# A change to a kernel

A Trainium2 kernel in Tile. Each change is traced through the code before it is run; then its result is given, and at the end why.

## The inputs

From the reference program:

~~~python
D_MODEL = 1024
BATCH = 1
SEQ = 256
DEPTH = 2
HEAD_DIM = 64
ATTN_HEADS = 8
ATTN_WIDTH = ATTN_HEADS * HEAD_DIM
GLA_HEADS = 4
GLA_DK = 64
GLA_DV = 128
GLA_K_WIDTH = GLA_HEADS * GLA_DK
GLA_V_WIDTH = GLA_HEADS * GLA_DV
GLA_GATE_RANK = 16
GLA_TAU = 16.0
GLA_CHUNK = 64
MIX_WIDTH = ATTN_WIDTH + GLA_V_WIDTH
IN_WIDTH = 3 * ATTN_WIDTH + 2 * GLA_K_WIDTH + 2 * GLA_V_WIDTH + GLA_GATE_RANK
D_FF = -(-8 * D_MODEL // (3 * 256)) * 256
ROPE_THETA = 500000.0
ROPE_DIM = HEAD_DIM // 4
DILATED_PATTERNS = ((128, 1), (512, 4), (2048, 16))
N_PATTERNS = len(DILATED_PATTERNS)
N_KEYS = DILATED_PATTERNS[0][0] // DILATED_PATTERNS[0][1] + 1
Q_BLOCK = 128
RMS_EPS = 1e-6
kernel_name = "hymba_dilated_gla_hybrid"
F32 = jnp.float32
_drawn_inputs = setup_inputs
def setup_inputs(seed: int = 0) -> dict:
    key = jax.random.key(seed)
    ks = jax.random.split(key, 16)
    L, D = DEPTH, D_MODEL
    def nrm(k, shape, fan_in):
        return jax.random.normal(k, shape, F32) * (fan_in ** -0.5)
    def gain(k, shape):
        return 1.0 + 0.05 * jax.random.normal(k, shape, F32)
    return {
        "x": jax.random.normal(ks[0], (BATCH, SEQ, D), F32),
        "mix_pre_norm": gain(ks[1], (L, D)),
        "mix_post_norm": gain(ks[2], (L, D)),
        "ffn_pre_norm": gain(ks[3], (L, D)),
        "ffn_post_norm": gain(ks[4], (L, D)),
        "w_in": nrm(ks[5], (L, D, IN_WIDTH), D),
        "gla_w_gate_up": nrm(ks[6], (L, GLA_GATE_RANK, GLA_K_WIDTH), GLA_GATE_RANK),
        "gla_b_gate": 0.1 * jax.random.normal(ks[7], (L, GLA_K_WIDTH), F32),
        "gla_out_norm": gain(ks[8], (L, GLA_V_WIDTH)),
        "attn_out_norm": gain(ks[9], (L, ATTN_WIDTH)),
        "w_out": nrm(ks[10], (L, MIX_WIDTH, D), MIX_WIDTH),
        "w_gate": nrm(ks[11], (L, D, D_FF), D),
        "w_up": nrm(ks[12], (L, D, D_FF), D),
        "w_down": nrm(ks[13], (L, D_FF, D), D_FF),
    }
def setup_inputs(seed=0):
    import zlib
    import numpy as np
    out = dict(_drawn_inputs(seed))
    spreads = {}
    factors = {}
    for name, (base, spread) in spreads.items():
        noise = np.random.default_rng([zlib.crc32(name.encode()), seed]).standard_normal(out[name].shape)
        drawn = base * np.exp(spread * noise) if base else spread * noise
        out[name] = __import__('jax').numpy.asarray(drawn.astype(out[name].dtype))
    for name, factor in factors.items():
        out[name] = (out[name] * factor).astype(out[name].dtype)
    return out
~~~

## The kernel

This version passes the check below.

~~~python
import math
from contextlib import ExitStack
import numpy as np
import concourse.bacc as bacc
import concourse.bass as bass
import concourse.tile as tile
from concourse import mybir
from concourse._compat import with_exitstack
from concourse.bass_utils import run_bass_kernel_spmd
from concourse.masks import make_identity
F32 = mybir.dt.float32
R32 = mybir.dt.float32r
I32 = mybir.dt.int32
AF = mybir.ActivationFunctionType
ALU = mybir.AluOpType
PSUM = bass.MemoryType.PSUM
P = 128
S = 256
D = 1024
L = 2
H = 8
HD = 64
AW = 512
GH = 4
GDK = 64
GDV = 128
RANK = 16
CH = 64
IN_W = 3088
DFF = 2816
ROPE = 16
TAU = 16.0
EPS = 1e-6
NEG = -1e30
LEVELS = (16, 8, 4, 2, 1)
FF_CHUNKS = (512, 512, 512, 512, 384, 384)
AHEAD = 6
LOAD_STEPS = 5
NW = 9
NRAW = 3
NWARM = 6
UNITS0 = [(n, j) for n in ("gqk", "aq", "ak", "gr", "gv", "av") for j in range(2)]
UNITS1 = [("gqk", 0), ("aq", 0), ("gqk", 1), ("aq", 1)] + UNITS0[4:]
DELAY = {
    "pre_tp": 1, "post_var": 2, "post_add": 1,
    "gla_tp": 1, "gla_z": 2, "gla_ls": 2, "gla_dve": 1, "gla_gram": 1,
    "go_mm": 1, "go_sq": 1, "go_var": 2, "go_r": 1, "go_tp": 1,
    "gate1": 2, "gate2": 1, "gate3": 1,
    "rope": 1, "rope_tp": 2, "score0": 1, "score_sm": 1, "prob_tp": 3, "group": 2,
    "ao_mm": 1, "ao_n": 1, "ao_sq": 1, "ao_var": 1, "ao_r": 1, "ao_tp": 1,
    "hid_tp": 2, "hid_tp_late": 17,
}
class Pacer:
    def __init__(self):
        self.now = 0
        self.tasks = []
        self.pumps = []
    def spawn(self, gen, delay=0):
        if delay > 0:
            self.tasks.append([self.now + delay, len(self.tasks), gen])
        else:
            self._advance(gen)
    def _advance(self, gen):
        for d in gen:
            if d > 0:
                self.tasks.append([self.now + d, len(self.tasks), gen])
                return
    def step(self):
        self.now += 1
        due = [t for t in self.tasks if t[0] <= self.now]
        self.tasks = [t for t in self.tasks if t[0] > self.now]
        for t in sorted(due, key=lambda t: (t[0], t[1])):
            self._advance(t[2])
        for p in self.pumps:
            p()
@with_exitstack
def trunk(ctx: ExitStack, tc: tile.TileContext, io: dict):
    nc = tc.nc
    const = ctx.enter_context(tc.tile_pool(name="const", bufs=1))
    wpool = ctx.enter_context(tc.tile_pool(name="wpool", bufs=NW))
    sb = ctx.enter_context(tc.tile_pool(name="sb", bufs=2))
    ps = ctx.enter_context(tc.tile_pool(name="ps", bufs=2, space=PSUM))
    ctx.enter_context(tc.manual_schedule())
    pace = Pacer()
    def bank(tag, name):
        return ps.tile([P, 512], F32, tag=tag, bufs={"mm": 2, "tp": 2, "ac": 4}[tag], name=name)
    def t2(name):
        return sb.tile([P, 512], F32, tag="t2", bufs=5, name=name)
    def small(name, n=1):
        return sb.tile([P, n], F32, tag="small", bufs=20, name=name)
    queue = []
    def add(key, srcs, rows, n):
        step = max(1, 1056 // n)
        for k0 in range(0, rows, step):
            queue.append((key, k0, min(step, rows - k0), n, srcs))
    for l in range(L):
        w_in, w_out = io["w_in"][l], io["w_out"][l]
        add((l, "gqk"), [w_in[:, 1536:2048], w_in[:, 3072:3088]], 8, 528)
        for name, c0 in (("aq", 0), ("ak", 512), ("gr", 2560), ("gv", 2048), ("av", 1024)):
            add((l, name), [w_in[:, c0:c0 + 512]], 8, 512)
        add((l, "wo_g"), [w_out[512:1024, :]], 4, 1024)
        add((l, "wo_a"), [w_out[0:512, :]], 4, 1024)
        f0 = 0
        for c, fw in enumerate(FF_CHUNKS):
            add((l, "gate", c), [io["w_gate"][l][:, f0:f0 + fw]], 8, fw)
            add((l, "up", c), [io["w_up"][l][:, f0:f0 + fw]], 8, fw)
            if c:
                add((l, "down", c - 1), [io["w_down"][l][f0 - FF_CHUNKS[c - 1]:f0, :]],
                    FF_CHUNKS[c - 1] // P, 1024)
            f0 += fw
        last = len(FF_CHUNKS) - 1
        add((l, "down", last), [io["w_down"][l][f0 - FF_CHUNKS[last]:f0, :]],
            FF_CHUNKS[last] // P, 1024)
    where = {}
    for i, q in enumerate(queue):
        where.setdefault(q[0], []).append(i)
    raws, parts, issued = [], [], []
    uses = [0] * len(queue)
    freed = [None] * len(queue)
    front = [0]
    def load_next():
        key, k0, kk, n, srcs = queue[len(raws)]
        raw = wpool.tile([P, kk, n], F32, tag="raw", bufs=NRAW, name="raw")
        c0 = 0
        for src in srcs:
            w = src.shape[1]
            nc.sync.dma_start(raw[:, :, c0:c0 + w],
                              src[k0 * P:(k0 + kk) * P, :].rearrange("(k p) n -> p k n", p=P))
            c0 += w
        raws.append(raw)
        issued.append(pace.now)
    def split_next():
        key, k0, kk, n, srcs = queue[len(parts)]
        raw = raws[len(parts)]
        hi = wpool.tile([P, kk, n], R32, tag="wh", name="wh")
        lo = wpool.tile([P, kk, n], R32, tag="wl", name="wl")
        nc.scalar.activation(hi, raw, AF.Copy)
        nc.vector.tensor_tensor(lo, raw, hi.bitcast(F32), op=ALU.subtract)
        parts.append((hi, lo))
    def can_split():
        i = len(parts)
        if i >= len(queue) or i >= len(raws):
            return False
        if pace.now - issued[i] < LOAD_STEPS:
            return False
        return i < NW or (freed[i - NW] is not None and freed[i - NW] < pace.now)
    def pump():
        if can_split() and len(parts) <= front[0] + AHEAD:
            split_next()
        while len(raws) < len(queue) and len(raws) < len(parts) + NRAW:
            load_next()
    def need(i):
        front[0] = max(front[0], i)
        while len(parts) <= i:
            if len(raws) <= i:
                load_next()
            split_next()
        return parts[i]
    def project(key, xt, outs, first=True, last=True, col_outer=False):
        idx = where[key]
        steps = []
        for i in idx:
            _, k0, kk, n, _ = queue[i]
            for k in range(kk):
                for o in range(len(outs)):
                    steps.append((o if col_outer else 0, i, k0, k, o))
        if col_outer:
            steps.sort()
        nk = sum(queue[i][2] for i in idx)
        cols, c = [], 0
        for o in outs:
            cols.append(slice(c, c + o.shape[-1]))
            c += o.shape[-1]
        left = {i: queue[i][2] * len(outs) for i in idx}
        for _, i, k0, k, o in steps:
            hi, lo = need(i)
            xh, xl = xt[k0 + k]
            w_h, w_l = hi[:, k, cols[o]], lo[:, k, cols[o]]
            f = first and k0 + k == 0
            e = last and k0 + k == nk - 1
            nc.tensor.matmul(outs[o], xh, w_h, start=f, stop=False)
            nc.tensor.matmul(outs[o], xh, w_l, start=False, stop=False)
            nc.tensor.matmul(outs[o], xl, w_h, start=False, stop=e)
            left[i] -= 1
            if left[i] == 0:
                uses[i] += 1
                if uses[i] == 2:
                    freed[i] = pace.now
            if outs[o].shape[-1] > 300 or o % 2:
                yield
    def gain(src, n, tag, bufs, eng=None):
        t = sb.tile([P, n], F32, tag=tag, bufs=bufs, name=tag)
        (eng or nc.sync).dma_start(t, bass.AP(tensor=src.tensor, offset=src.offset,
                                              ap=[[0, P], [1, n]]))
        return t
    gains = []
    for l in range(L):
        gains += [io["mix_pre_norm"][l], io["mix_post_norm"][l],
                  io["ffn_pre_norm"][l], io["ffn_post_norm"][l]]
    gtiles = {}
    def load_gain(i):
        if i < len(gains):
            gtiles[i] = gain(gains[i], D, "gain", 2)
    def rstd_of(parts_, n):
        v = small("var", n)
        if len(parts_) == 1:
            nc.vector.tensor_scalar(v, parts_[0], EPS, None, op0=ALU.add)
        else:
            nc.vector.scalar_tensor_tensor(v, parts_[0], EPS, parts_[1], op0=ALU.add, op1=ALU.add)
        r = small("rstd", n)
        nc.gpsimd.tensor_tensor(r, v, nhalf[:, :n], op=ALU.pow)
        return r
    def transpose_pe(src, t0, m, name):
        tp = bank("tp", f"tp_{name}")
        for i in range(m):
            nc.tensor.transpose(tp[:, i * P:(i + 1) * P],
                                src[:, (t0 + i) * P:(t0 + i + 1) * P], ident)
        return tp.rearrange("p (k t) -> p k t", t=P)[:, :m, :]
    def split_x(tv, m, j, name):
        hi = sb.tile([P, 4, P], R32, tag=f"xt{j}", bufs=6, name=f"xh_{name}")
        lo = sb.tile([P, 4, P], R32, tag=f"xt{j}", bufs=6, name=f"xl_{name}")
        nc.scalar.activation(hi[:, :m, :], tv, AF.Copy)
        nc.vector.tensor_tensor(lo[:, :m, :], tv, hi[:, :m, :].bitcast(F32), op=ALU.subtract)
        return [(hi[:, i, :], lo[:, i, :]) for i in range(m)]
    def pre_norm(j, gi, out):
        g = gtiles[gi]
        hx = sb.tile([P, D], F32, tag="wide", bufs=2, name="hx")
        xt = []
        tvs = []
        for i in range(2):
            c = slice(i * 512, (i + 1) * 512)
            nc.vector.tensor_tensor(hx[:, c], h[j][:, c], g[:, c], op=ALU.mult)
        for i in range(2):
            yield DELAY["pre_tp"] if i == 0 else 0
            tvs.append(transpose_pe(hx, 4 * i, 4, "x"))
            xt += split_x(tvs[i], 4, j, "x")
        if j == 1 and gi:
            load_gain(gi + 2)
        ms = small("ms")
        nc.scalar.activation(hx, h[j], AF.Square, scale=1.0 / 32.0, accum_out=ms)
        out[j] = (xt, rstd_of([ms], 1))
    def post_norm(j, banks, gi, then):
        g = gtiles[gi]
        ms, ts = [], []
        for i in range(2):
            t = t2("pn")
            junk = t2("sq")
            m = small("msh")
            nc.scalar.activation(junk, banks[i], AF.Square, scale=1.0 / 32.0, accum_out=m)
            nc.vector.tensor_tensor(t, banks[i], g[:, i * 512:(i + 1) * 512], op=ALU.mult)
            ms.append(m)
            ts.append(t)
        yield DELAY["post_var"]
        r = rstd_of(ms, 1)
        yield DELAY["post_add"]
        for i in range(2):
            c = slice(i * 512, (i + 1) * 512)
            nc.vector.scalar_tensor_tensor(h[j][:, c], ts[i], r, h[j][:, c],
                                           op0=ALU.mult, op1=ALU.add)
            if then is None:
                nc.sync.dma_start(io["out"][0, j * P:(j + 1) * P, c], h[j][:, c])
        if j == 1:
            load_gain(gi + 2)
        if then is not None:
            yield from then
    def mixer(l, xin, xout):
        gi = 4 * l
        st = [dict() for _ in range(2)]
        mixed = [[None] * 8 for _ in range(2)]
        gup = sb.tile([RANK + 1, 256], F32, tag="gup", bufs=1, name="gup")
        g_attn = g_gla = None
        def row_gains():
            nonlocal g_gla
            nc.sync.dma_start(gup[0:RANK, :], io["gla_w_gate_up"][l])
            nc.sync.dma_start(gup[RANK:RANK + 1, :], io["gla_b_gate"][l:l + 1, :])
            g_gla = gain(io["gla_out_norm"][l], AW, "ghead", 1)
        def attn_gain():
            nonlocal g_attn
            g_attn = gain(io["attn_out_norm"][l], AW, "ghead", 1)
        def copy_out(src, j, t):
            nc.scalar.activation(t, src, AF.Copy, scale=xin[j][1])
            return t
        def rows(hd):
            return slice((hd % 2) * GDK, (hd % 2 + 1) * GDK)
        def col(hd, t0):
            return (hd // 2) * P + t0
        def gla(j, qk):
            s = st[j]
            qks = sb.tile([P, 529], F32, tag="qks", bufs=1, name="qks")
            nc.gpsimd.memset(qks[:, 528:529], 1.0)
            for i in range(2):
                copy_out(qk[i][:, :264], j, qks[:, i * 264:(i + 1) * 264])
            yield DELAY["gla_tp"]
            ltp = bank("tp", "ltp")
            nc.tensor.transpose(ltp[0:RANK + 1, 0:P], qks[:, 512:529], ident)
            lowt = sb.tile([RANK + 1, P], F32, tag="lowt", bufs=2, name="lowt")
            nc.vector.tensor_copy(lowt, ltp[0:RANK + 1, 0:P])
            tp = bank("tp", "tp_gqk")
            for i, c in enumerate((2, 3, 0, 1)):
                nc.tensor.transpose(tp[:, i * P:(i + 1) * P], qks[:, c * P:(c + 1) * P], ident)
            kq = sb.tile([P, 512], F32, tag="kq", bufs=2, name="kq")
            nc.vector.tensor_copy(kq[:, 0:256], tp[:, 0:256])
            nc.scalar.activation(kq[:, 256:512], tp[:, 256:512], AF.Copy, scale=GDK ** -0.5)
            yield DELAY["gla_z"]
            zb = bank("tp", "z")
            for p in range(2):
                nc.tensor.matmul(zb[:, p * P:(p + 1) * P], gup[:, p * P:(p + 1) * P], lowt,
                                 start=True, stop=True)
            z = zb[:, 0:256]
            e = sb.tile([P, 256], F32, tag="lsig", bufs=1, name="lsig")
            nc.scalar.activation(e, z, AF.Abs)
            nc.scalar.activation(e, e, AF.Exp, scale=-1.0)
            nc.scalar.activation(e, e, AF.Ln, bias=1.0)
            yield DELAY["gla_ls"]
            nc.vector.scalar_tensor_tensor(e, z, 0.0, e, op0=ALU.min, op1=ALU.subtract)
            b = sb.tile([P, 256], F32, tag="decay", bufs=1, name="decay")
            nc.vector.tensor_tensor_scan(b, scanm, e, 0.0, op0=ALU.mult, op1=ALU.add)
            b3 = b.rearrange("p (a t) -> p a t", t=P)
            exs = [sb.tile([P, 4, 256], F32, tag="wide", bufs=2, name=f"ex{i}") for i in range(2)]
            def ex(i):
                return exs[i // 4][:, i % 4, :]
            order = (32,) + LEVELS
            for i, ll in enumerate(order):
                bv = b.rearrange("p (n w l) -> p n w l", w=2, l=ll)
                ev = ex(i).rearrange("p (n w l) -> p n w l", w=2, l=ll)
                n = 256 // (2 * ll)
                ref = bv[:, :, 0, ll - 1:ll].to_broadcast([P, n, ll])
                nc.vector.tensor_tensor(ev[:, :, 0, :], ref, bv[:, :, 0, :], op=ALU.subtract)
                nc.vector.tensor_tensor(ev[:, :, 1, :], bv[:, :, 1, :], ref, op=ALU.subtract)
                if i % 2:
                    yield DELAY["gla_dve"]
                if i == 3:
                    nc.scalar.activation(exs[0], exs[0], AF.Exp, scale=1.0 / TAU)
            e64 = ex(6).rearrange("p (a t) -> p a t", t=P)
            bl0 = b3[:, :, CH - 1:CH]
            bl1 = b3[:, :, P - 1:P]
            nc.vector.tensor_tensor(e64[:, :, 0:CH], bl0.to_broadcast([P, 2, CH]),
                                    b3[:, :, 0:CH], op=ALU.subtract)
            nc.vector.tensor_copy(e64[:, :, CH:P], b3[:, :, CH:P])
            xa = ex(7).rearrange("p (a t) -> p a t", t=P)
            if j == 0:
                nc.vector.tensor_tensor(xa[:, :, 0:CH], e64[:, :, 0:CH],
                                        bl1.to_broadcast([P, 2, CH]), op=ALU.add)
                nc.vector.tensor_tensor(xa[:, :, CH:P], bl1.to_broadcast([P, 2, CH]),
                                        b3[:, :, CH:P], op=ALU.subtract)
            else:
                nc.vector.tensor_copy(xa[:, :, 0:CH], b3[:, :, 0:CH])
                nc.vector.tensor_tensor(xa[:, :, CH:P], b3[:, :, CH:P],
                                        bl0.to_broadcast([P, 2, CH]), op=ALU.add)
            nc.scalar.activation(exs[1], exs[1], AF.Exp, scale=1.0 / TAU)
            yield DELAY["gla_dve"]
            for i, ll in enumerate(order + (64,)):
                n = 256 // (2 * ll)
                mixv = bass.AP(tensor=kq.tensor, offset=kq.offset,
                               ap=[kq.ap[0], [2 * ll, n], [256 + ll, 2], [1, ll]])
                ev = ex(i).rearrange("p (n w l) -> p n w l", w=2, l=ll)
                nc.vector.tensor_tensor(ev, ev, mixv, op=ALU.mult)
                if i % 2:
                    yield DELAY["gla_dve"]
            half = kq[:, 0:256] if j == 0 else kq[:, 256:512]
            cross = sb.tile([P, 256], F32, tag=f"cross{j}", bufs=1, name=f"cross{j}")
            nc.vector.tensor_tensor(cross, half, ex(7), op=ALU.mult)
            s["cross"] = cross
            yield DELAY["gla_gram"]
            nlev = len(LEVELS) + 1
            fine = [bank("ac", f"fine{r}") for r in range(2)]
            for i in range(nlev):
                for hd in range(GH):
                    r = rows(hd)
                    o0 = i * 64 + (hd // 2) * 32
                    for g in range(4):
                        cc = col(hd, 32 * g)
                        if i < len(LEVELS):
                            lt = ex(1 + i)[r, cc:cc + 32]
                            rt = lt
                        else:
                            lt = kq[r, cc:cc + 32]
                            rt = kq[r, 256 + cc:256 + cc + 32]
                        nc.tensor.matmul(fine[hd % 2][32 * g:32 * g + 32, o0:o0 + 32],
                                         lt, rt, start=True, stop=True)
            coarse = [bank("ac", f"coarse{r}") for r in range(2)]
            for hd in range(GH):
                r = rows(hd)
                cc = col(hd, 0)
                dst = coarse[hd % 2]
                p = hd // 2
                nc.tensor.matmul(dst[0:64, p * 64:(p + 1) * 64], ex(6)[r, cc:cc + 64],
                                 ex(6)[r, cc + 64:cc + 128], start=True, stop=True)
                for g in range(2):
                    nc.tensor.matmul(dst[64 * g:64 * g + 32, 128 + p * 32:160 + p * 32],
                                     ex(0)[r, cc + 64 * g:cc + 64 * g + 32],
                                     ex(0)[r, cc + 64 * g + 32:cc + 64 * g + 64],
                                     start=True, stop=True)
                if j == 1:
                    nc.tensor.matmul(dst[:, 256 + p * P:256 + (p + 1) * P],
                                     st[0]["cross"][r, cc:cc + P], cross[r, cc:cc + P],
                                     start=True, stop=True)
            pt = gla_pt[j].rearrange("p (b a) t -> p a b t", a=2)
            dg = sb.tile([P, 2, 2, 32], F32, tag="dg", bufs=1, name="dg")
            nc.gpsimd.memset(dg, 0.0)
            if j == 1:
                s["pab"] = sb.tile([P, GH, P], F32, tag="pab", bufs=1, name="pab")
                pab = s["pab"].rearrange("p (b a) t -> p a b t", a=2)
            for r in range(2):
                for i in range(nlev):
                    nc.vector.copy_predicated(
                        dg[:, r, :, :], gmask[:, i:i + 1, :].to_broadcast([P, 2, 32]),
                        fine[r][:, i * 64:(i + 1) * 64].rearrange("p (b t) -> p b t", t=32))
                yield DELAY["gla_dve"]
                nc.scalar.activation(pt[0:64, r, :, 64:128],
                                     coarse[r][0:64, 0:128].rearrange("p (b t) -> p b t", t=64),
                                     AF.Copy)
                for g in range(2):
                    q = slice(64 * g, 64 * g + 32)
                    nc.scalar.activation(
                        pt[q, r, :, 64 * g + 32:64 * g + 64],
                        coarse[r][q, 128:192].rearrange("p (b t) -> p b t", t=32), AF.Copy)
                if j == 1:
                    nc.scalar.activation(
                        pab[:, r, :, :],
                        coarse[r][:, 256:512].rearrange("p (b t) -> p b t", t=P), AF.Copy)
            yield DELAY["gla_dve"]
            for g in range(4):
                q = slice(32 * g, 32 * g + 32)
                nc.scalar.activation(pt[q, :, :, q], dg[q, :, :, :], AF.Copy)
        def gla_out(j, gv):
            s = st[j]
            t = sb.tile([P, 512], F32, tag="gv", bufs=2, name="gv")
            s["gv"] = copy_out(gv, j, t)
            yield DELAY["go_mm"]
            ob = bank("ac", "gla_o")
            for hd in range(GH):
                c = slice(hd * GDV, (hd + 1) * GDV)
                if j == 1:
                    nc.tensor.matmul(ob[:, c], s["pab"][:, hd, :], st[0]["gv"][:, c],
                                     start=True, stop=False)
                nc.tensor.matmul(ob[:, c], gla_pt[j][:, hd, :], s["gv"][:, c],
                                 start=(j == 0), stop=True)
            yield DELAY["go_sq"]
            sq = t2("gsq")
            ms = small("gms", GH)
            for hd in range(GH):
                c = slice(hd * GDV, (hd + 1) * GDV)
                nc.scalar.activation(sq[:, c], ob[:, c], AF.Square, scale=GDV ** -0.5,
                                     accum_out=ms[:, hd:hd + 1])
            on = t2("gon")
            nc.vector.tensor_tensor(on, ob, s["gate"], op=ALU.mult)
            yield DELAY["go_var"]
            r = rstd_of([ms], GH)
            yield DELAY["go_r"]
            nc.vector.tensor_tensor(on.rearrange("p (a t) -> p a t", t=GDV),
                                    on.rearrange("p (a t) -> p a t", t=GDV),
                                    r[:, :, None].to_broadcast([P, GH, GDV]), op=ALU.mult)
            yield DELAY["go_tp"]
            mixed[j][4:8] = split_x(transpose_pe(on, 0, 4, "g"), 4, j, "g")
        def gate_of(j, gr):
            x = copy_out(gr, j, t2("grs"))
            e = sb.tile([P, 512], F32, tag="gate", bufs=2, name="gate")
            st[j]["gate"] = e
            nc.scalar.activation(e, x, AF.Abs)
            nc.scalar.activation(e, e, AF.Exp, scale=-1.0)
            nc.scalar.activation(e, e, AF.Ln, bias=1.0)
            yield DELAY["gate1"]
            nc.vector.scalar_tensor_tensor(e, x, 0.0, e, op0=ALU.min, op1=ALU.subtract)
            nc.vector.tensor_tensor(x, x, g_gla, op=ALU.mult)
            if j == 1:
                attn_gain()
            yield DELAY["gate2"]
            nc.scalar.activation(e, e, AF.Exp)
            yield DELAY["gate3"]
            nc.vector.tensor_tensor(e, e, x, op=ALU.mult)
        kt = sb.tile([P, 4, 2 * P], F32, tag="kt", bufs=1, name="kt")
        def roped_t(j, src, dst):
            t = copy_out(src, j, t2("qk_sb"))
            v = t.rearrange("p (a d) -> p a d", d=HD)
            cs = rope[:, j, 0:1, :].to_broadcast([P, H, ROPE])
            sn0 = rope[:, j, 1:2, 0:8].to_broadcast([P, H, 8])
            sn1 = rope[:, j, 1:2, 8:16].to_broadcast([P, H, 8])
            a = sb.tile([P, H, ROPE], F32, tag="ra", bufs=1, name="ra")
            c = sb.tile([P, H, ROPE], F32, tag="rc", bufs=1, name="rc")
            yield DELAY["rope"]
            nc.vector.tensor_tensor(a, v[:, :, 0:ROPE], cs, op=ALU.mult)
            nc.vector.tensor_tensor(c[:, :, 0:8], v[:, :, 8:16], sn0, op=ALU.mult)
            nc.vector.tensor_tensor(c[:, :, 8:16], v[:, :, 0:8], sn1, op=ALU.mult)
            nc.vector.tensor_tensor(v[:, :, 0:ROPE], a, c, op=ALU.add)
            yield DELAY["rope_tp"]
            tv = transpose_pe(t, 0, 4, "heads")
            nc.scalar.activation(dst, tv, AF.Copy)
        def attn_q(j, src):
            qt = sb.tile([P, 4, P], F32, tag="qt", bufs=2, name="qt")
            st[j]["qt"] = qt
            yield from roped_t(j, src, qt)
        def attn_k(j, src):
            s = st[j]
            yield from roped_t(j, src, kt[:, :, j * P:(j + 1) * P])
            yield DELAY["score0"]
            nk = P * (j + 1)
            per = 512 // nk
            lc = logc[:, 0, :] if j == 0 else logc[:, 1:3, :].rearrange("p a t -> p (a t)")
            nm = small("nmax", H)
            rs = small("rsum", H)
            s["rs"] = rs
            s["pts"] = {}
            groups = [[q + r for q in range(0, H, 2)][i:i + per]
                      for i in range(0, H // 2, per) for r in range(2)]
            def one_group(gi, heads):
                sc = bank("ac", "score")
                for i, hd in enumerate(heads):
                    r = slice((hd % 2) * HD, (hd % 2 + 1) * HD)
                    nc.tensor.matmul(sc[:, i * nk:(i + 1) * nk], s["qt"][r, hd // 2, :],
                                     kt[r, hd // 2, 0:nk], start=True, stop=True)
                pr = sb.tile([P, 512], F32, tag="prob", bufs=2, name="prob")
                yield DELAY["score_sm"]
                for i, hd in enumerate(heads):
                    c = slice(i * nk, (i + 1) * nk)
                    one = slice(hd, hd + 1)
                    nc.vector.tensor_tensor_reduce(pr[:, c], sc[:, c], lc, -HD ** -0.5, -4.0 * NEG,
                                                   ALU.add, ALU.min, nm[:, one])
                    nc.scalar.activation(pr[:, c], pr[:, c], AF.Exp, bias=nm[:, one], scale=-1.0,
                                         accum_out=rs[:, one])
                yield DELAY["prob_tp"]
                tp = bank("tp", "tp_prob")
                for i in range(4):
                    nc.tensor.transpose(tp[:, i * P:(i + 1) * P], pr[:, i * P:(i + 1) * P], ident)
                pt = sb.tile([P, 512], F32, tag="ptile", bufs=6, name="ptile")
                if gi % 2:
                    nc.vector.tensor_copy(pt, tp)
                else:
                    nc.scalar.activation(pt, tp, AF.Copy)
                for i, hd in enumerate(heads):
                    s["pts"][hd] = (pt, i * (j + 1))
            for gi, heads in enumerate(groups):
                pace.spawn(one_group(gi, heads))
                yield DELAY["group"]
        def attn_v(j, src):
            s = st[j]
            t = sb.tile([P, 512], F32, tag="av", bufs=2, name="av")
            s["av"] = copy_out(src, j, t)
            yield DELAY["ao_mm"]
            ob = bank("ac", "att_o")
            nb = j + 1
            for hd in range(H):
                pt, i = s["pts"][hd]
                c = slice(hd * HD, (hd + 1) * HD)
                for m in range(nb):
                    nc.tensor.matmul(ob[:, c], pt[:, (i + m) * P:(i + m + 1) * P],
                                     st[m]["av"][:, c], start=(m == 0), stop=(m == nb - 1))
            ri = small("rinv", H)
            nc.vector.reciprocal(ri, s["rs"])
            yield DELAY["ao_n"]
            on = t2("aon")
            nc.vector.tensor_tensor(on.rearrange("p (a t) -> p a t", t=HD),
                                    ob.rearrange("p (a t) -> p a t", t=HD),
                                    ri[:, :, None].to_broadcast([P, H, HD]), op=ALU.mult)
            yield DELAY["ao_sq"]
            sq = t2("asq")
            ms = small("ams")
            nc.scalar.activation(sq, on, AF.Square, scale=AW ** -0.5, accum_out=ms)
            yield DELAY["ao_var"]
            r = rstd_of([ms], 1)
            yield DELAY["ao_r"]
            nc.vector.scalar_tensor_tensor(on, on, r, g_attn, op0=ALU.mult, op1=ALU.mult)
            yield DELAY["ao_tp"]
            mixed[j][0:4] = split_x(transpose_pe(on, 0, 4, "a"), 4, j, "a")
        task = {"gqk": gla, "aq": attn_q, "ak": attn_k, "gr": gate_of, "gv": gla_out, "av": attn_v}
        def unit(name, j):
            while xin[j] is None:
                yield
            if name == "gqk":
                outs = [bank("mm", "gqk0"), bank("ac", "gqk1")]
                yield from project((l, name), xin[j][0], [o[:, :264] for o in outs])
                pace.spawn(gla(j, outs))
            else:
                pb = bank("mm", name)
                yield from project((l, name), xin[j][0], [pb])
                pace.spawn(task[name](j, pb))
        nc.scalar.preload_act_table_set("natural_log_exp_and_others")
        order = UNITS0 if l == 0 else UNITS1
        for n, (name, j) in enumerate(order):
            if n == 1:
                row_gains()
            yield from unit(name, j)
        for j in range(2):
            bk = [bank("ac", f"wo{i}") for i in range(2)]
            for part, lo in (("wo_g", 4), ("wo_a", 0)):
                while mixed[j][lo] is None:
                    yield
                yield from project((l, part), mixed[j][lo:lo + 4], bk, first=(lo == 4),
                                   last=(lo == 0))
            pace.spawn(post_norm(j, bk, gi + 1, pre_norm(j, gi + 2, xout)))
    def ffn(l, xin, xout):
        gi = 4 * l + 3
        nch = len(FF_CHUNKS)
        acc = [None, None]
        hid = {}
        nc.scalar.preload_act_table(AF.Silu)
        sgs = {}
        def gate(c, j):
            while xin[j] is None:
                yield
            fw = FF_CHUNKS[c]
            gb = bank("mm", "gate_ps")
            yield from project((l, "gate", c), xin[j][0], [gb[:, :fw]])
            sgs[j] = t2("sg")
            nc.scalar.activation(sgs[j][:, :fw], gb[:, :fw], AF.Silu, scale=xin[j][1])
        def up(c, j):
            fw = FF_CHUNKS[c]
            ub = bank("mm", "up_ps")
            yield from project((l, "up", c), xin[j][0], [ub[:, :fw]])
            pace.spawn(hidden(c, j, ub[:, :fw], sgs[j]))
        def hidden(c, j, ub, sg):
            m = FF_CHUNKS[c] // P
            nc.vector.scalar_tensor_tensor(sg[:, :m * P], ub, xin[j][1], sg[:, :m * P],
                                           op0=ALU.mult, op1=ALU.mult)
            yield DELAY["hid_tp"] if c in (0, nch - 1) else DELAY["hid_tp_late"]
            hid[c, j] = split_x(transpose_pe(sg, 0, m, "h"), m, j, "h")
        def down(c, j):
            if acc[j] is None:
                acc[j] = [bank("ac", f"dn{j}{i}") for i in range(2)]
            while (c, j) not in hid:
                yield
            yield from project((l, "down", c), hid[c, j], acc[j], first=(c == 0),
                               last=(c == nch - 1), col_outer=(c == nch - 1))
        for c in range(nch):
            if c == 0:
                seq = [(gate, 0), (up, 0), (gate, 1), (up, 1)]
            else:
                seq = [(gate, 0), (gate, 1), (up, 0), (up, 1)]
            for part, j in seq:
                yield from part(c, j)
            if 0 < c < nch - 1:
                for j in range(2):
                    yield from down(c - 1, j)
        for j in range(2):
            yield from down(nch - 2, j)
            yield from down(nch - 1, j)
            then = pre_norm(j, gi + 1, xout) if l + 1 < L else None
            pace.spawn(post_norm(j, acc[j], gi, then))
    warm = t2("warm")
    nc.vector.memset(warm, 0.0)
    nhalf = const.tile([P, 4], F32, name="nhalf")
    ident = const.tile([P, P], F32, name="ident")
    make_identity(nc, ident)
    nc.gpsimd.memset(nhalf, -0.5)
    h = [const.tile([P, D], F32, name=f"h{j}") for j in range(2)]
    for i in range(2):
        c = slice(i * 512, (i + 1) * 512)
        nc.sync.dma_start(h[0][:, c], io["x"][0, 0:P, c])
    gtiles[0] = gain(gains[0], D, "gain", 2)
    load_next()
    nc.sync.dma_start(h[1], io["x"][0, P:2 * P, :])
    load_next()
    load_next()
    logc = const.tile([P, 3, P], F32, name="logc")
    rope = const.tile([P, 2, 2, ROPE], F32, name="rope")
    scanm = const.tile([P, 2 * P], F32, name="scanm")
    gmask = const.tile([P, len(LEVELS) + 1, 32], I32, name="gmask")
    gla_pt = []
    for j in range(2):
        t = const.tile([P, GH, P], F32, name=f"gla_pt{j}")
        nc.gpsimd.memset(t, 0.0)
        gla_pt.append(t)
    wps = bank("ac", "warm")
    for _ in range(NWARM):
        nc.tensor.matmul(wps, warm[:, :P], warm, start=True, stop=True)
    xt = [None, None]
    pace.pumps.append(pump)
    pace.spawn(pre_norm(0, 0, xt))
    pace.step()
    for _ in range(2):
        split_next()
        load_next()
    pace.spawn(pre_norm(1, 0, xt))
    def consts():
        for t, name in ((rope, "rope"), (scanm, "scanm"), (logc, "logc"), (gmask, "gmask")):
            nc.sync.dma_start(t, io[name])
        yield 8
        load_gain(1)
        load_gain(2)
    pace.spawn(consts(), 4)
    def main():
        x = xt
        for l in range(L):
            xf = [None, None]
            yield from mixer(l, x, xf)
            x = [None, None]
            yield from ffn(l, xf, x)
    for _ in main():
        pace.step()
    while pace.tasks:
        pace.step()
def tables():
    t = np.arange(S)
    dist = t[:, None] - t[None, :]
    mult = ((dist >= 0) & (dist <= 128)).astype(np.float64)
    mult += (dist >= 0) & (dist % 4 == 0) & (dist <= 512)
    mult += (dist >= 0) & (dist % 16 == 0) & (dist <= 2048)
    lc = np.where(mult > 0, 8.0 * np.log(np.maximum(mult, 1.0)), NEG).astype(np.float32)
    logc = np.stack([lc[:P, :P], lc[P:, :P], lc[P:, P:]], axis=1)
    half = ROPE // 2
    inv = np.float32(500000.0) ** (-(np.arange(half, dtype=np.float32) * np.float32(2.0))
                                   / np.float32(ROPE))
    ang = t.astype(np.float32)[:, None] * inv.astype(np.float32)[None, :]
    cos, sin = np.cos(ang), np.sin(ang)
    rope = np.stack([np.concatenate([cos, cos], 1), np.concatenate([-sin, sin], 1)], axis=1)
    rope = rope.reshape(2, P, 2, ROPE).transpose(1, 0, 2, 3).astype(np.float32)
    scanm = np.ones((P, 2 * P), np.float32)
    scanm[:, ::CH] = 0.0
    s = np.arange(32)[:, None]
    u = np.arange(32)[None, :]
    ms = [(s // (2 * ll) == u // (2 * ll)) & (s % (2 * ll) < ll) & (u % (2 * ll) >= ll)
          for ll in LEVELS] + [s == u]
    gmask = np.tile(np.stack(ms, axis=1), (4, 1, 1)).astype(np.int32)
    return {"logc": logc, "rope": rope, "scanm": scanm, "gmask": gmask}
def kernel(**inputs):
    arrays = {k: np.ascontiguousarray(np.asarray(v)) for k, v in inputs.items()}
    arrays.update({k: np.ascontiguousarray(v) for k, v in tables().items()})
    nc = bacc.Bacc("TRN2", target_bir_lowering=False, num_devices=1)
    io = {}
    for k, v in arrays.items():
        io[k] = nc.dram_tensor(k, v.shape, mybir.dt.from_np(v.dtype), kind="ExternalInput").ap()
    io["out"] = nc.dram_tensor("out_0_dram", arrays["x"].shape, F32, kind="ExternalOutput").ap()
    with tile.TileContext(nc) as tc:
        trunk(tc, io)
    if not nc.is_finalized():
        nc.finalize()
    r = run_bass_kernel_spmd(nc, [arrays], core_ids=[0])
    return r.results[0]["out_0_dram"]
~~~

## The check

Each version is built for the chip and then run in the instruction-level simulator with its race detector on. The run must end, and the outputs must be finite and agree with the reference within bounds. A version can fail by a data race, a semaphore race, a deadlock, NaN or inf, wrong values, a read of memory that it has not written, or a refusal by the build. The simulator fills memory that was never written with NaN and refuses most reads of bytes that still belong to an earlier tile. Tile gives a tile its slot at its first write; tiles of one tag take their slots in the order in which the code first writes them, while other ready work may be reordered; a deadlock over slots is found when the kernel is built. The race detector takes semaphore waits and drains, with what follows from them, as order. Queue order serves between TensorE's matmuls and transposes, except in the row-tile case below; on another engine it does not order a compute instruction's write after an earlier compute instruction's read, whatever the distance. It also counts as data races, when nothing orders them, two engines on one PSUM bank and 32-partition quadrant, reads included; two matmuls from different row tiles of one tiling mode into one bank and quadrant; and two Pool instructions in which different Q7 cores both read or both write the same 16 partitions, the cores being counted from each operand's start partition. A wait on an engine's compute instruction covers its earlier compute instructions. Most reads of SBUF or PSUM bytes last written under another tensor's name are refused, padding included.

## Change 1, to the kernel above

~~~diff
--- before.py
+++ after.py
@@ -1,4 +1,4 @@
-import math
+import itertools
 from contextlib import ExitStack
 import numpy as np
 import concourse.bacc as bacc
@@ -39,10 +39,10 @@
 NW = 9
 NRAW = 3
 NWARM = 6
-UNITS0 = [(n, j) for n in ("gqk", "aq", "ak", "gr", "gv", "av") for j in range(2)]
-UNITS1 = [("gqk", 0), ("aq", 0), ("gqk", 1), ("aq", 1)] + UNITS0[4:]
+UNITS0 = [(n, j) for n in ("aq", "ak", "gr", "gv", "av") for j in range(2)]
+UNITS1 = [("gqk", 0), ("aq", 0), ("gqk", 1), ("aq", 1)] + UNITS0[2:]
 DELAY = {
-    "pre_tp": 1, "post_var": 2, "post_add": 1,
+    "pre_tp": 1, "pre_sq": 3, "gla_b": 12, "post_var": 2, "post_add": 1,
     "gla_tp": 1, "gla_z": 2, "gla_ls": 2, "gla_dve": 1, "gla_gram": 1,
     "go_mm": 1, "go_sq": 1, "go_var": 2, "go_r": 1, "go_tp": 1,
     "gate1": 2, "gate2": 1, "gate3": 1,
@@ -80,7 +80,7 @@
     wpool = ctx.enter_context(tc.tile_pool(name="wpool", bufs=NW))
     sb = ctx.enter_context(tc.tile_pool(name="sb", bufs=2))
     ps = ctx.enter_context(tc.tile_pool(name="ps", bufs=2, space=PSUM))
-    ctx.enter_context(tc.manual_schedule())
+    ctx.enter_context(tc.manual_schedule(engines={nc.tensor.engine, nc.sync.engine, nc.scalar.engine, nc.gpsimd.engine}))
     pace = Pacer()
     def bank(tag, name):
         return ps.tile([P, 512], F32, tag=tag, bufs={"mm": 2, "tp": 2, "ac": 4}[tag], name=name)
@@ -234,11 +234,14 @@
             yield DELAY["pre_tp"] if i == 0 else 0
             tvs.append(transpose_pe(hx, 4 * i, 4, "x"))
             xt += split_x(tvs[i], 4, j, "x")
+        rs = out[2]
+        out[j] = xt
         if j == 1 and gi:
             load_gain(gi + 2)
+        yield DELAY["pre_sq"]
         ms = small("ms")
         nc.scalar.activation(hx, h[j], AF.Square, scale=1.0 / 32.0, accum_out=ms)
-        out[j] = (xt, rstd_of([ms], 1))
+        rs[j] = rstd_of([ms], 1)
     def post_norm(j, banks, gi, then):
         g = gtiles[gi]
         ms, ts = [], []
@@ -278,7 +281,7 @@
             nonlocal g_attn
             g_attn = gain(io["attn_out_norm"][l], AW, "ghead", 1)
         def copy_out(src, j, t):
-            nc.scalar.activation(t, src, AF.Copy, scale=xin[j][1])
+            nc.scalar.activation(t, src, AF.Copy, scale=xin[2][j])
             return t
         def rows(hd):
             return slice((hd % 2) * GDK, (hd % 2 + 1) * GDK)
@@ -563,18 +566,35 @@
             yield DELAY["ao_tp"]
             mixed[j][0:4] = split_x(transpose_pe(on, 0, 4, "a"), 4, j, "a")
         task = {"gqk": gla, "aq": attn_q, "ak": attn_k, "gr": gate_of, "gv": gla_out, "av": attn_v}
+        def first_pair():
+            outs = [[bank("mm", "gqk0"), bank("ac", "gqk1")] for _ in range(2)]
+            runs = {}
+            for part in range(4):
+                for j in range(2):
+                    while xin[j] is None:
+                        yield
+                    if j not in runs:
+                        runs[j] = project((l, "gqk"), xin[j], [o[:, :264] for o in outs[j]])
+                    yield from itertools.islice(runs[j], 2)
+            for j in range(2):
+                for _ in runs[j]:
+                    pass
+                pace.spawn(gla(j, outs[j]), j * DELAY["gla_b"])
         def unit(name, j):
             while xin[j] is None:
                 yield
             if name == "gqk":
                 outs = [bank("mm", "gqk0"), bank("ac", "gqk1")]
-                yield from project((l, name), xin[j][0], [o[:, :264] for o in outs])
+                yield from project((l, name), xin[j], [o[:, :264] for o in outs])
                 pace.spawn(gla(j, outs))
             else:
                 pb = bank("mm", name)
-                yield from project((l, name), xin[j][0], [pb])
+                yield from project((l, name), xin[j], [pb])
                 pace.spawn(task[name](j, pb))
-        nc.scalar.preload_act_table_set("natural_log_exp_and_others")
+        if l:
+            nc.scalar.preload_act_table_set("natural_log_exp_and_others")
+        if l == 0:
+            yield from first_pair()
         order = UNITS0 if l == 0 else UNITS1
         for n, (name, j) in enumerate(order):
             if n == 1:
@@ -600,17 +620,17 @@
                 yield
             fw = FF_CHUNKS[c]
             gb = bank("mm", "gate_ps")
-            yield from project((l, "gate", c), xin[j][0], [gb[:, :fw]])
+            yield from project((l, "gate", c), xin[j], [gb[:, :fw]])
             sgs[j] = t2("sg")
-            nc.scalar.activation(sgs[j][:, :fw], gb[:, :fw], AF.Silu, scale=xin[j][1])
+            nc.scalar.activation(sgs[j][:, :fw], gb[:, :fw], AF.Silu, scale=xin[2][j])
         def up(c, j):
             fw = FF_CHUNKS[c]
             ub = bank("mm", "up_ps")
-            yield from project((l, "up", c), xin[j][0], [ub[:, :fw]])
+            yield from project((l, "up", c), xin[j], [ub[:, :fw]])
             pace.spawn(hidden(c, j, ub[:, :fw], sgs[j]))
         def hidden(c, j, ub, sg):
             m = FF_CHUNKS[c] // P
-            nc.vector.scalar_tensor_tensor(sg[:, :m * P], ub, xin[j][1], sg[:, :m * P],
+            nc.vector.scalar_tensor_tensor(sg[:, :m * P], ub, xin[2][j], sg[:, :m * P],
                                            op0=ALU.mult, op1=ALU.mult)
             yield DELAY["hid_tp"] if c in (0, nch - 1) else DELAY["hid_tp_late"]
             hid[c, j] = split_x(transpose_pe(sg, 0, m, "h"), m, j, "h")
@@ -636,20 +656,24 @@
             yield from down(nch - 1, j)
             then = pre_norm(j, gi + 1, xout) if l + 1 < L else None
             pace.spawn(post_norm(j, acc[j], gi, then))
+    nc.scalar.preload_act_table_set("natural_log_exp_and_others")
     warm = t2("warm")
     nc.vector.memset(warm, 0.0)
     nhalf = const.tile([P, 4], F32, name="nhalf")
     ident = const.tile([P, P], F32, name="ident")
     make_identity(nc, ident)
     nc.gpsimd.memset(nhalf, -0.5)
+    ones = const.tile([1, P], F32, name="ones")
+    nc.vector.memset(ones, 1.0)
+    grow = sb.tile([1, D], F32, tag="wide", bufs=2, name="grow")
     h = [const.tile([P, D], F32, name=f"h{j}") for j in range(2)]
+    nc.sync.dma_start(grow, gains[0].rearrange("(a n) -> a n", a=1))
     for i in range(2):
         c = slice(i * 512, (i + 1) * 512)
         nc.sync.dma_start(h[0][:, c], io["x"][0, 0:P, c])
-    gtiles[0] = gain(gains[0], D, "gain", 2)
+    load_next()
     load_next()
     nc.sync.dma_start(h[1], io["x"][0, P:2 * P, :])
-    load_next()
     load_next()
     logc = const.tile([P, 3, P], F32, name="logc")
     rope = const.tile([P, 2, 2, ROPE], F32, name="rope")
@@ -663,13 +687,20 @@
     wps = bank("ac", "warm")
     for _ in range(NWARM):
         nc.tensor.matmul(wps, warm[:, :P], warm, start=True, stop=True)
-    xt = [None, None]
+    gtiles[0] = sb.tile([P, D], F32, tag="gain", bufs=2, name="gain")
+    for i in range(2):
+        c = slice(i * 512, (i + 1) * 512)
+        gb = bank("tp", "gain_ps")
+        nc.tensor.matmul(gb, ones, grow[:, c], start=True, stop=True)
+        nc.scalar.activation(gtiles[0][:, c], gb, AF.Copy)
+    xt = [None, None, {}]
     pace.pumps.append(pump)
     pace.spawn(pre_norm(0, 0, xt))
+    split_next()
+    load_next()
     pace.step()
-    for _ in range(2):
-        split_next()
-        load_next()
+    split_next()
+    load_next()
     pace.spawn(pre_norm(1, 0, xt))
     def consts():
         for t, name in ((rope, "rope"), (scanm, "scanm"), (logc, "logc"), (gmask, "gmask")):
@@ -681,9 +712,9 @@
     def main():
         x = xt
         for l in range(L):
-            xf = [None, None]
+            xf = [None, None, {}]
             yield from mixer(l, x, xf)
-            x = [None, None]
+            x = [None, None, {}]
             yield from ffn(l, xf, x)
     for _ in main():
         pace.step()
~~~

### Trace

1. Hunks in order.
- `import itertools` replaces `math`, which is unused.
- `UNITS0` loses "gqk". `UNITS1` slices `UNITS0[2:]`, which is the same tail as before (ak, gr, gv, av).
- `DELAY` gains `pre_sq` = 3 and `gla_b` = 12.
- `manual_schedule` now names tensor, sync, scalar and gpsimd; vector is left out.
- `pre_norm` publishes `out[j] = xt` first and sets `rs[j]` three steps later. It touches `hx` (tag "wide") and "small".
- `copy_out`, `gate` and `hidden` read `xin[2][j]`.
- `first_pair` interleaves both gqk projections on two "mm" and two "ac" banks, and spawns `gla(1)` 12 steps late.
- The table preload moves.
- New tiles: `ones` [1,128] in const and `grow` [1,1024] in "wide". Gain 0 is broadcast by matmul through two "tp" banks, and the loads and splits are reordered.

2. Timing of `rs[j]`. The `rs[j]` write comes three steps after `out[j]`. Its readers follow a `project` of 8 yields (512 columns, or 264×2 with the yield on odd `o`). `gate` with fw = 384 also yields, since 384 > 300. So the key exists 8 steps after `xt` appears, which is later than 3.

3. `first_pair` by hand. The gqk key has step = 1056//528 = 2, giving 4 parts with kk = 2, 32 matmul triples over both tiles, and 8 yields per run.
- Prologue: `pre_norm(0)` starts at now = 0 and finishes its transposes at now = 1. `pre_norm(1)` is spawned at now = 1 and publishes `xt[1]` at now = 2.
- Main yields twice for j = 0 (now = 3), so `xin[1]` is set when it is needed. `rs[0]` is set at 4 and `rs[1]` at 5.
- 16 yields end at now = 17. The drain loops run the remaining `left`/`uses` code after the last yield, which is nothing further, because `uses` is updated before the yield.
- The accumulation groups sit in four separate banks, each with its own `start`.

4. Gain broadcast. `ones` is set by memset and `grow` is filled by DMA before the matmul. With K = 1, M = 128 and N = 512 fp32, the output fills one bank. ScalarE copies PSUM to SBUF into both halves of `gtiles[0]`.
- "wide" has 2 slots: `grow`, `hx0`, then `hx1`, which waits for `grow`'s two matmuls; those need only the DMA.
- `exs[0]` and `exs[1]` later wait for the Squares at steps 4 and 5. These close without a cycle.

5. `row_gains` placement. The loop keeps `if n == 1: row_gains()`, and `row_gains` holds the only writes of `gup`:
`nc.sync.dma_start(gup[0:RANK, :], ...)` and `gup[RANK:RANK + 1, :]`.
The reader is in `gla`: `nc.tensor.matmul(zb[...], gup[:, p * P:(p + 1) * P], lowt, ...)`.
Before the change, unit 0 was ("gqk", 0). `gla(0)` was spawned, ran to `yield DELAY["gla_tp"]`, and `row_gains()` was traced in the same step, three steps ahead of the `z` matmul. Does the write still come before the read for l = 0?

6. Count for l = 0.
- At now = 17, `pace.spawn(gla(0, ...), 0)` advances at once to the yield of 1, due at 18. `gla(1)` is due at 29.
- Unit n = 0 is now ("aq", 0). Its project has step = 1056//512 = 2, 8 k-steps and one yield each, so it yields at now = 17 through 24 and returns at now = 25.
- At 18, `gla(0)` does its transposes and yields `gla_z` = 2. At 20 it traces the two `z` matmuls that read `gup`.
- `row_gains()` runs at n = 1, at now = 25.
The read of `gup` is therefore traced five steps before its first write in program order.

7. What follows from that order. Dependencies come from the order of access in the trace. The matmul at 20 has no earlier writer to wait on, and the DMA at 25 becomes a write after that read, ordered behind it.
- `gup` has its own tag with bufs = 1, and no tile of that tag has been written in layer 0. The stationary operands of the two `z` matmuls therefore cover 17 partitions × 256 floats that nothing has written under the name `gup`.
- The check lists such a read as a failure. If the read were served as NaN fill, `z`, `e`, `b` and the GLA output of tile 0 would be NaN.
- A tile gets its slot at its first write, so this read also comes before the slot assignment. How the builder treats that is not printed, and the Trainium skill does not say.

8. Other users of `row_gains`. `g_gla` is read in `gate_of` for unit ("gr", 0), n = 4, well after 25. `gla(1)` reads `gup` at 32, after the DMA. For l = 1, `UNITS1` begins with ("gqk", 0), so `row_gains` precedes the read as before. The fault is confined to tile 0 of layer 0.

9. Constants. `consts` is spawned at now = 1 with delay 4 and issues its DMAs at 5. `scanm` is first read at 22 and `rope` at 26. `load_gain(1)` and `load_gain(2)` are traced at 13. Gain 2 takes gain 0's slot after both `pre_norm` multiplies. All of these writes come ahead of their reads.

10. PSUM slots, briefly.
- "mm" has 2 slots, held by `gqk0` of both tiles. Unit ("aq", 0) takes tile 0's slot, freed by the ScalarE copy traced at 17.
- Unit ("aq", 1) at 25 needs another slot. The aq0 bank is freed by `copy_out` traced at 25, while tile 1's `gqk0` is held until 29. If a freed slot can be taken, aq1 uses aq0's.
- For "ac", tile 1's `gqk1` is released at 29. `gla(0)` reaches `fine` and `coarse` at about 30 (22, three yields to 25, 26, three yields to 29, the gram yield to 30), so four banks are free by then.
- A cycle would arise only if aq1 had to wait for tile 1's bank while ScalarE instructions traced before 29 waited on TensorE work behind aq1. The `exs` activations at 24–25 depend on `z` from step 20, and the aq0 copy depends on earlier matmuls. The `tp_heads` transpose at 28 sits behind aq1, and its ScalarE copy precedes the copy at 29. A strict slot rotation would therefore deadlock; the pool draws from free slots, so this remains a possibility only.

11. Weighing. The `gup` read at step 20 ahead of its DMA at step 25 happens on every schedule, because it is fixed in the trace order. The slot cycle of step 10 depends on the allocation and is less likely. A build refusal of the early read is possible but not shown by the printed lines. The forecast is a failure on a read of memory that was never written.

Verdict before the run: it reads memory that it has not written, or goes out of bounds (chance of passing: 3 in 100).

### Result

The version read memory that it had not written, or went out of bounds.

~~~text
RuntimeError: Attempt to read data for sbuf tensor gup_156 (id: 35) accessed memory that's uninitialized
~~~

## Trying a fix

Steps 5 to 7 found it: `gup_156` in the message is the layer 0 `gup`, read by the `z` matmuls at step 20 before `row_gains()` at 25. `n == l` traces the writes at 17 in layer 0 and leaves layer 1 at `n` = 1; `id: 35` needs no reading.

~~~diff
--- before.py
+++ after.py
@@ -598,5 +598,5 @@
         order = UNITS0 if l == 0 else UNITS1
         for n, (name, j) in enumerate(order):
-            if n == 1:
+            if n == l:
                 row_gains()
             yield from unit(name, j)
~~~

In layer 0 the `gup` DMAs are now traced at 17, after `gla(0)` yields and three steps before its `z` matmuls, so those matmuls wait for them. Both `gup` and `g_gla` are first tiles of one-slot tags, so the earlier DMAs wait for no slot and add no space. The failing version was already built, which speaks against a slot deadlock. A race or wrong value later in the run could still have been hidden. Chance of passing: 88 in 100.

The patched version passed the check.

The pass confirms that tracing the `gup` DMAs before the `z` matmuls clears the failure; no race or wrong value was hidden behind it in this check. The patched version was not run on a chip. The patch cures the fault and gives up no part of the change: the interleaved `first_pair`, its four banks and `gla_b` stay, and the call in layer 1 does not move. The printed code shows no other place to mend.

## Why change 1 failed

The rule comes from the code and the message: a tile must be written, in trace order, before a matmul reads it, and a DMA traced after the reader is only ordered behind it. Before the change unit 0 was `("gqk", 0)`, so `row_gains()` came 1 + 2 = 3 steps before the matmuls that read `gup`.

A chip would be harmed too (not run): no load precedes the read, so tile 0 of layer 0 would form its GLA gates from leftover SBUF bytes.

The trace in hindsight. The forecast of the failure was right. Step 6 decided it, after step 5 raised the question; the counts 17, 18, 20, 25, 29, 30 and 32 recount correctly. Two side sentences are wrong as written, without effect on the verdict. Step 2 says that the key exists 8 steps after `xt` appears: the key is set 3 steps after, and its readers come at least 8 steps after. Step 4 says that the two matmuls on `grow` need only the DMA: they also read `ones`, so they need its memset too. Step 7 left the builder's treatment of a read before the first write open: the build accepted it, and the simulator stopped at the read. Step 10 left a slot cycle on the "mm" banks possible. The patched version keeps the banks and `gla_b` unchanged, and it built and ran, so that cycle did not arise there.

To carry over. When a change removes or moves entries of a paced unit list, recount in pacer steps every load triggered by position in that list (such as `if n == 1`) against the first traced read of the tile it fills.
